# Rename of the per-token cumulative log-decay table shared by the DeltaNet gate phase and the DeltaNet scan

A Trainium2 kernel in raw Bass, reviewed for correctness before it was run.

## The reference

~~~python
import math
import jax, jax.numpy as jnp
from jax import lax
import numpy as np
D_MODEL = 1024
BATCH = 1
SEQ = 2048
DEPTH = 1
GDN_HEADS = 4
GDN_DK = 128
GDN_DV = 128
CONV_K = 4
CHUNK = 64
ATTN_HEADS = 8
ATTN_DH = 64
DILATED_PAIRS = ((128, 1), (512, 4), (2048, 16))
QBLK = 128
NUM_BUCKETS = 32
REL_MAX_DIST = 2048
N_GROUPS = 4
EXPERTS_PER_GROUP = 8
N_EXPERTS = N_GROUPS * EXPERTS_PER_GROUP
TOP_K = 2
D_EXPERT = 256
MOE_BLK = 128
EPS = 1e-6
NEG_INF = -1e30
GDN_QK_W = GDN_HEADS * GDN_DK
GDN_V_W = GDN_HEADS * GDN_DV
ATTN_W = ATTN_HEADS * ATTN_DH
MIX_W = GDN_V_W + ATTN_W
GDN_CONV_W = 2 * GDN_QK_W + GDN_V_W
IN_COLS = GDN_CONV_W + GDN_V_W + 2 * GDN_HEADS + 3 * ATTN_W
kernel_name = "hybrid_gdn_dilated_attn_hmoe_block"
def rmsnorm(x, g):
    xf = x.astype(jnp.float32)
    y = xf * lax.rsqrt(jnp.mean(xf * xf, axis=-1, keepdims=True) + EPS)
    return (y * g.astype(jnp.float32)).astype(x.dtype)
def l2norm(x):
    return x * lax.rsqrt(jnp.sum(x * x, axis=-1, keepdims=True) + EPS)
def causal_dwconv(x, w):
    k = w.shape[0]
    return lax.conv_general_dilated(
        x, w.astype(x.dtype)[:, None, :], window_strides=(1,), padding=[(k - 1, 0)],
        dimension_numbers=("NWC", "WIO", "NWC"), feature_group_count=x.shape[-1])
def t5_bucket(dist):
    max_exact = NUM_BUCKETS // 2
    d_f = jnp.maximum(dist, 1).astype(jnp.float32)
    large = max_exact + (jnp.log(d_f / max_exact) / math.log(REL_MAX_DIST / max_exact)
                         * (NUM_BUCKETS - max_exact)).astype(jnp.int32)
    large = jnp.minimum(large, NUM_BUCKETS - 1)
    return jnp.where(dist < max_exact, dist, large)
def gated_delta_rule(q, k, v, beta, g):
    bsz, seq, nh, dk = q.shape
    dv = v.shape[-1]
    n = seq // CHUNK
    def chunks(t):
        return t.reshape(bsz, n, CHUNK, nh, -1).transpose(0, 3, 1, 2, 4)
    q, k, v = chunks(q), chunks(k), chunks(v)
    beta = beta.reshape(bsz, n, CHUNK, nh).transpose(0, 3, 1, 2)
    G = jnp.cumsum(g.reshape(bsz, n, CHUNK, nh).transpose(0, 3, 1, 2), axis=-1)
    idx = jnp.arange(CHUNK)
    diff = G[..., :, None] - G[..., None, :]
    dec_incl = jnp.exp(jnp.where(idx[:, None] >= idx[None, :], diff, -jnp.inf))
    dec_strict = jnp.where(idx[:, None] > idx[None, :], dec_incl, 0.0)
    kb = k * beta[..., None]
    a_mat = jnp.einsum("bhnik,bhnjk->bhnij", kb, k) * dec_strict + jnp.eye(CHUNK, dtype=q.dtype)
    rhs = jnp.concatenate([v * beta[..., None], kb * jnp.exp(G)[..., None]], axis=-1)
    sol = lax.linalg.triangular_solve(a_mat, rhs, left_side=True, lower=True, unit_diagonal=True)
    u0, w = sol[..., :dv], sol[..., dv:]
    a_qk = jnp.einsum("bhnik,bhnjk->bhnij", q, k) * dec_incl
    qg = q * jnp.exp(G)[..., None]
    kg = k * jnp.exp(G[..., -1:] - G)[..., None]
    gl = jnp.exp(G[..., -1])
    def step(state, inp):
        u0_c, w_c, qg_c, kg_c, aqk_c, gl_c = inp
        u = u0_c - jnp.einsum("bhck,bhkv->bhcv", w_c, state)
        o = jnp.einsum("bhck,bhkv->bhcv", qg_c, state) + jnp.einsum("bhij,bhjv->bhiv", aqk_c, u)
        state = gl_c[..., None, None] * state + jnp.einsum("bhck,bhcv->bhkv", kg_c, u)
        return state, o
    xs = tuple(jnp.moveaxis(t, 2, 0) for t in (u0, w, qg, kg, a_qk, gl))
    s0 = jnp.zeros((bsz, nh, dk, dv), jnp.float32)
    _, o = lax.scan(step, s0, xs)
    return o.transpose(1, 0, 3, 2, 4).reshape(bsz, seq, nh, dv)
def dilated_branch(q, k, v, rel_bias, window, dil):
    bsz, seq, nh, dh = q.shape
    steps = window // dil
    L = seq // dil
    Lp = -(-L // QBLK) * QBLK
    nb = Lp // QBLK
    def to_sub(t):
        t = t.reshape(bsz, L, dil, nh, dh).transpose(0, 2, 1, 3, 4)
        t = jnp.pad(t, ((0, 0), (0, 0), (0, Lp - L), (0, 0), (0, 0)))
        return t.reshape(bsz, dil, nb, QBLK, nh, dh)
    def band(t):
        prev = jnp.pad(t, ((0, 0), (0, 0), (1, 0), (0, 0), (0, 0), (0, 0)))[:, :, :-1]
        return jnp.concatenate([prev, t], axis=3)
    qb = to_sub(q)
    kk, vv = band(to_sub(k)), band(to_sub(v))
    s = jnp.einsum("brnqhd,brnkhd->brnhqk", qb, kk) * (dh ** -0.5)
    qi = jnp.arange(QBLK)[:, None]
    kj = jnp.arange(2 * QBLK)[None, :]
    delta = qi + QBLK - kj
    in_win = (delta >= 0) & (delta <= steps)
    bias = rel_bias.astype(jnp.float32)[t5_bucket(jnp.maximum(delta, 0) * dil)]
    s = s + bias.transpose(2, 0, 1)
    key_pos = jnp.arange(nb)[:, None] * QBLK - QBLK + kj
    valid = in_win[None] & (key_pos >= 0)[:, None, :]
    s = jnp.where(valid[:, None], s, NEG_INF)
    m = jnp.max(s, axis=-1, keepdims=True)
    p = jnp.exp(s - m)
    den = jnp.sum(p, axis=-1)
    o = jnp.einsum("brnhqk,brnkhd->brnqhd", p, vv) / den.transpose(0, 1, 2, 4, 3)[..., None]
    lse = (m[..., 0] + jnp.log(den)).transpose(0, 1, 2, 4, 3)
    o = o.reshape(bsz, dil, Lp, nh, dh)[:, :, :L].transpose(0, 2, 1, 3, 4).reshape(bsz, seq, nh, dh)
    lse = lse.reshape(bsz, dil, Lp, nh)[:, :, :L].transpose(0, 2, 1, 3).reshape(bsz, seq, nh)
    return o, lse
def hybrid_mixer(h, w_in, w_conv, a_log, dt_bias, gdn_norm, attn_norm, w_out, rel_bias):
    bsz, seq, _ = h.shape
    f32 = jnp.float32
    p = h @ w_in
    s1 = GDN_CONV_W
    s2 = s1 + GDN_V_W
    s3 = s2 + GDN_HEADS
    s4 = s3 + GDN_HEADS
    qkv_a, z, b_raw, a_raw, qkv_b = p[..., :s1], p[..., s1:s2], p[..., s2:s3], p[..., s3:s4], p[..., s4:]
    qkv_a = jax.nn.silu(causal_dwconv(qkv_a, w_conv)).astype(f32)
    qa = l2norm(qkv_a[..., :GDN_QK_W].reshape(bsz, seq, GDN_HEADS, GDN_DK)) * (GDN_DK ** -0.5)
    ka = l2norm(qkv_a[..., GDN_QK_W:2 * GDN_QK_W].reshape(bsz, seq, GDN_HEADS, GDN_DK))
    va = qkv_a[..., 2 * GDN_QK_W:].reshape(bsz, seq, GDN_HEADS, GDN_DV)
    beta = jax.nn.sigmoid(b_raw.astype(f32))
    g = -jnp.exp(a_log.astype(f32)) * jax.nn.softplus(a_raw.astype(f32) + dt_bias.astype(f32))
    oa = gated_delta_rule(qa, ka, va, beta, g)
    oa = rmsnorm(oa, gdn_norm) * jax.nn.silu(z.astype(f32).reshape(bsz, seq, GDN_HEADS, GDN_DV))
    oa = oa.reshape(bsz, seq, GDN_V_W)
    qkv_b = qkv_b.astype(f32)
    qb = qkv_b[..., :ATTN_W].reshape(bsz, seq, ATTN_HEADS, ATTN_DH)
    kb = qkv_b[..., ATTN_W:2 * ATTN_W].reshape(bsz, seq, ATTN_HEADS, ATTN_DH)
    vb = qkv_b[..., 2 * ATTN_W:].reshape(bsz, seq, ATTN_HEADS, ATTN_DH)
    outs, lses = [], []
    for window, dil in DILATED_PAIRS:
        o_i, lse_i = dilated_branch(qb, kb, vb, rel_bias, window, dil)
        outs.append(o_i)
        lses.append(lse_i)
    wts = jax.nn.softmax(jnp.stack(lses, axis=-1), axis=-1)
    ob = jnp.sum(jnp.stack(outs, axis=-1) * wts[:, :, :, None, :], axis=-1)
    ob = rmsnorm(ob.reshape(bsz, seq, ATTN_W), attn_norm)
    y = jnp.concatenate([oa, ob], axis=-1).astype(h.dtype)
    return y @ w_out
def hierarchical_moe(h, w_rg, w_re, w_gate, w_up, w_down):
    bsz, seq, d = h.shape
    f32 = jnp.float32
    T = bsz * seq
    xt = h.reshape(T, d)
    xf = xt.astype(f32)
    gp = jax.nn.softmax(xf @ w_rg.astype(f32), axis=-1)
    gprob, gidx = lax.top_k(gp, 1)
    el = (xf @ w_re.astype(f32)).reshape(T, N_GROUPS, EXPERTS_PER_GROUP)
    el = jnp.take_along_axis(el, gidx[:, :, None], axis=1)[:, 0]
    eprob, eidx = lax.top_k(jax.nn.softmax(el, axis=-1), TOP_K)
    eprob = eprob / jnp.sum(eprob, axis=-1, keepdims=True)
    gates = gprob * eprob
    expert = gidx * EXPERTS_PER_GROUP + eidx
    A = T * TOP_K
    flat_e = expert.reshape(A).astype(jnp.int32)
    flat_tok = jnp.repeat(jnp.arange(T, dtype=jnp.int32), TOP_K)
    flat_w = gates.reshape(A)
    order = jnp.argsort(flat_e)
    se, stok, sw = flat_e[order], flat_tok[order], flat_w[order]
    counts = jax.ops.segment_sum(jnp.ones((A,), jnp.int32), flat_e, num_segments=N_EXPERTS)
    starts = jnp.cumsum(counts) - counts
    padded = (counts + MOE_BLK - 1) // MOE_BLK * MOE_BLK
    pends = jnp.cumsum(padded)
    pstarts = pends - padded
    dest = pstarts[se] + jnp.arange(A, dtype=jnp.int32) - starts[se]
    P = -(-A // MOE_BLK) * MOE_BLK + N_EXPERTS * MOE_BLK
    nblk = P // MOE_BLK
    buf_tok = jnp.zeros((P,), jnp.int32).at[dest].set(stok)
    buf_w = jnp.zeros((P,), f32).at[dest].set(sw)
    blk_start = jnp.arange(nblk, dtype=jnp.int32) * MOE_BLK
    blk_e = jnp.minimum(jnp.searchsorted(pends, blk_start, side="right"), N_EXPERTS - 1)
    xs = xt[buf_tok].reshape(nblk, MOE_BLK, d)
    def expert_block(args):
        xb, e = args
        hid = jax.nn.silu(xb @ w_gate[e]) * (xb @ w_up[e])
        return hid @ w_down[e]
    ys = lax.map(expert_block, (xs, blk_e)).reshape(P, d)
    out = jnp.zeros((T, d), ys.dtype).at[buf_tok].add(ys * buf_w[:, None].astype(ys.dtype))
    return out.reshape(bsz, seq, d)
def setup_inputs(seed: int = 0) -> dict:
    key = jax.random.key(seed)
    ks = jax.random.split(key, 22)
    f32 = jnp.float32
    D = D_MODEL
    def nrm(k, shape, scale):
        return jax.random.normal(k, shape, f32) * scale
    dt = jnp.exp(jax.random.uniform(ks[8], (DEPTH, GDN_HEADS), f32, math.log(1e-3), math.log(1e-1)))
    return {
        "x": nrm(ks[0], (BATCH, SEQ, D), 1.0),
        "c": nrm(ks[1], (BATCH, D), 1.0),
        "w_ada": nrm(ks[2], (DEPTH, D, 6 * D), 0.5 * D ** -0.5),
        "b_ada": nrm(ks[3], (DEPTH, 6 * D), 0.02),
        "norm_mix": 1.0 + nrm(ks[4], (DEPTH, D), 0.02),
        "w_in": nrm(ks[5], (DEPTH, D, IN_COLS), D ** -0.5),
        "w_conv": nrm(ks[6], (DEPTH, CONV_K, GDN_CONV_W), CONV_K ** -0.5),
        "a_log": jnp.log(jax.random.uniform(ks[7], (DEPTH, GDN_HEADS), f32, 1.0, 16.0)),
        "dt_bias": dt + jnp.log(-jnp.expm1(-dt)),
        "gdn_norm": 1.0 + nrm(ks[9], (DEPTH, GDN_DV), 0.02),
        "attn_norm": 1.0 + nrm(ks[10], (DEPTH, ATTN_W), 0.02),
        "w_out": nrm(ks[11], (DEPTH, MIX_W, D), MIX_W ** -0.5),
        "rel_bias": nrm(ks[12], (NUM_BUCKETS, ATTN_HEADS), 0.5),
        "norm_ffn": 1.0 + nrm(ks[13], (DEPTH, D), 0.02),
        "w_router_group": nrm(ks[14], (DEPTH, D, N_GROUPS), D ** -0.5),
        "w_router_expert": nrm(ks[15], (DEPTH, D, N_EXPERTS), D ** -0.5),
        "w_gate": nrm(ks[16], (DEPTH, N_EXPERTS, D, D_EXPERT), D ** -0.5),
        "w_up": nrm(ks[17], (DEPTH, N_EXPERTS, D, D_EXPERT), D ** -0.5),
        "w_down": nrm(ks[18], (DEPTH, N_EXPERTS, D_EXPERT, D), D_EXPERT ** -0.5),
        "norm_final": 1.0 + nrm(ks[19], (D,), 0.02),
    }
def reference(x, c, w_ada, b_ada, norm_mix, w_in, w_conv, a_log, dt_bias, gdn_norm, attn_norm,
              w_out, rel_bias, norm_ffn, w_router_group, w_router_expert, w_gate, w_up, w_down,
              norm_final):
    for l in range(DEPTH):
        mod = c @ w_ada[l] + b_ada[l]
        sh_a, sc_a, gt_a, sh_f, sc_f, gt_f = jnp.split(mod[:, None, :], 6, axis=-1)
        h = rmsnorm(x, norm_mix[l]) * (1.0 + sc_a) + sh_a
        x = x + gt_a * hybrid_mixer(h, w_in[l], w_conv[l], a_log[l], dt_bias[l], gdn_norm[l],
                                    attn_norm[l], w_out[l], rel_bias)
        h = rmsnorm(x, norm_ffn[l]) * (1.0 + sc_f) + sh_f
        x = x + gt_f * hierarchical_moe(h, w_router_group[l], w_router_expert[l], w_gate[l],
                                        w_up[l], w_down[l])
    return rmsnorm(x, norm_final)
_drawn_inputs = setup_inputs
def setup_inputs(seed=0):
    import zlib
    import numpy as np
    out = dict(_drawn_inputs(seed))
    spreads = {}
    factors = {'norm_mix': 3.374,
     'gdn_norm': 4.375,
     'attn_norm': 3.958,
     'norm_ffn': 2.683,
     'norm_final': 2.801}
    for name, (base, spread) in spreads.items():
        noise = np.random.default_rng([zlib.crc32(name.encode()), seed]).standard_normal(out[name].shape)
        drawn = base * np.exp(spread * noise) if base else spread * noise
        out[name] = __import__('jax').numpy.asarray(drawn.astype(out[name].dtype))
    for name, factor in factors.items():
        out[name] = (out[name] * factor).astype(out[name].dtype)
    return out
~~~

## The kernel before

This version passed the check below.

Parts that the change does not touch are left out, as marked.

~~~python
import concourse.bass as bass
from concourse import mybir
from contextlib import ExitStack, contextmanager
F32 = mybir.dt.float32
I32 = mybir.dt.int32
U32 = mybir.dt.uint32
ALU = mybir.AluOpType
ACT = mybir.ActivationFunctionType
AX = mybir.AxisListType
P = 128
T = 2048
NT = T // P
D = 1024
KD = D // P
EPS = 1e-6
NEG = -1e30
BANK = 512
GH = 4
GW = GH * P
CONV = 4
NCONV = 3 * GH
AH = 8
DH = 64
AW = AH * DH
BR = ((1, 16), (4, 4), (16, 1))
NB = len(BR)
BIAS_W = 384
NE = 32
NG = 4
EG = NE // NG
DE = 256
NBLK = (2 * T + NE * (P - 1)) // P
NTOK = 2 * GW + 8
C_ID = 0
C_UI = C_ID + P
C_US = C_UI + P
C_ONE = C_US + P
C_FLIP = C_ONE + P
C_NI = C_FLIP + P
C_PS = C_NI + P
C_L = C_PS + P
C_L1T = C_L + 7 * P
C_IOTA = C_L1T + P
C_BLK = C_IOTA + NE
C_TOK = C_BLK + NBLK
C_END = C_TOK + NT
def bucket_constants():
# ... lines 48 to 55 left out
    c[:, C_FLIP:C_FLIP + P] = r + k == P - 1
    c[:, C_NI:C_NI + P] = np.where(r <= k, 0, NEG)
    c[:, C_PS:C_PS + P] = np.where(r > k, 0, -NEG)
    for n in range(7):
        b = 1 << n
# ... lines 61 to 79 left out
class Chain:
    def __init__(self, eng, sem):
        self.eng, self.sem, self.base, self.n = eng, sem, 0, 0
    def __call__(self, ins):
        self.n += 1
        ins.then_inc(self.sem, 1)
        self.eng.wait_ge(self.sem, self.base + self.n)
    @contextmanager
# ... lines 88 to 99 left out
class Room:
# ... lines 101 to 109 left out
    def sb(self, name, shape, dt=F32):
        return self.ctx.enter_context(self.nc.sbuf_tensor(f"{self.tag}_{name}", shape, dt))
    def plain(self, name):
        self.sem_list.append(self.nc.alloc_semaphore(name=f"{self.tag}_{name}"))
# ... lines 114 to 130 left out
def adaln(nc, m, a):
    N = 6 * D // BANK // 2
    with Room(nc, "ada") as R:
# ... lines 134 to 150 left out
        with R.block() as block:
            @block.sync
            def _(sp):
                sp.dma_start(ct[:, :], a["c"]).then_inc(*c_in.inc)
                sp.dma_start(nrm[:, 0, :], row_bc(a["norm_mix"], D)).then_inc(*small_in.inc)
                sp.dma_start(nrm[:, 1, :], row_bc(a["norm_ffn"], D)).then_inc(*small_in.inc)
                sp.dma_start(m.cst[:, :], a["cst"]).then_inc(*small_in.inc)
                with sp.Fori(0, N) as i:
                    for b in range(2):
# ... lines 160 to 292 left out
def project_channels(nc, m, a):
    HIST = CONV - 1
    with Room(nc, "pc") as R:
# ... lines 296 to 309 left out
        RUNS = ((0, GH, True, True), (GH, GH // 2, True, False), (NCONV // 2, AW // P, False, False))
        with R.block() as block:
# ... lines 312 to 389 left out
            def _(dve):
# ... lines 391 to 395 left out
                for first, n, conv, norm in RUNS:
                    if not conv:
                        break
                    with link.loop(n, 2 * (3 + norm)) as j:
                        i = j + first
                        for b in range(2):
                            for g in range(4):
                                dve.wait_ge(*mm_read[g].n(2 * i + b + 1))
                            dve.wait_ge(*out[b].n(i))
                            link(nc.vector.tensor_scalar(cv[:, b, :], pre[:, b, 0:T], wc[:, bass.ds((2 * i + b) * CONV, 1)], None, ALU.mult))
                            for s in range(1, CONV):
                                ins = nc.vector.scalar_tensor_tensor(cv[:, b, :], pre[:, b, s:s + T], wc[:, bass.ds((2 * i + b) * CONV + s, 1)], cv[:, b, :], ALU.mult, ALU.add)
                                if s < CONV - 1:
                                    link(ins)
                            ins.then_inc(*cv_ready[b].inc)
                            if norm:
                                dve.wait_ge(*std_ready[b].n(i + 1))
                                link(nc.vector.reciprocal(rs[:, 0, :], rs[:, 0, :]))
                                nc.vector.tensor_tensor(cv[:, b, :], cv[:, b, :], rs[:, 0, :], ALU.mult).then_inc(*ready[b].inc)
def deltanet_gates(nc, m, a):
    N = NT * GH
    with Room(nc, "gg") as R:
        al = R.sb("al", [P, GH])
        dtb = R.sb("dtb", [P, GH])
        y = R.sb("y", [P, NT, GH])
        t = R.sb("t", [P, 3, NT, GH])
        small_in = R.sig("small_in", 16)
        y_ready, act_self, dve_self = R.sig("y_ready"), R.plain("act_self"), R.plain("dve_self")
        sp_ready, g_ready, sums_done, eg_ready, act_done = R.sig("sp_ready"), R.sig("g_ready"), R.sig("sums_done"), R.sig("eg_ready"), R.sig("act_done")
        diff_ready = R.sig("diff_ready")
        ps = m.ps
        ba = m.ba[:, :].rearrange("p (t n) -> p t n", n=8)
        last = ps[:, 1, 0:N]
        with R.block() as block:
            @block.sync
            def _(sp):
                sp.dma_start(al[:, :], row_bc(a["a_log"], GH)).then_inc(*small_in.inc)
                sp.dma_start(dtb[:, :], row_bc(a["dt_bias"], GH)).then_inc(*small_in.inc)
            @block.vector
            def _(dve):
                link = Chain(dve, dve_self)
                dve.wait_ge(*small_in.n(2))
                nc.vector.tensor_tensor(y[:, :, :], ba[:, :, GH:8], dtb[:, :].unsqueeze(1).to_broadcast([P, NT, GH]), ALU.add).then_inc(*y_ready.inc)
                dve.wait_ge(*sp_ready.n(1))
                link(nc.vector.scalar_tensor_tensor(y[:, :, :], y[:, :, :], 0.0, t[:, 1, :, :], ALU.max, ALU.add))
                nc.vector.scalar_tensor_tensor(m.g[:, :, :], y[:, :, :], -1.0, al[:, :].unsqueeze(1).to_broadcast([P, NT, GH]), ALU.mult, ALU.mult).then_inc(*g_ready.inc)
                dve.wait_ge(*sums_done.n(1))
                link(nc.vector.tensor_copy(m.gc[:, :], ps[:, 0, 0:N]))
                nc.vector.tensor_tensor(m.kdec[:, :], last, m.gc[:, :], ALU.subtract).then_inc(*diff_ready.inc)
                dve.wait_ge(*eg_ready.n(1))
                link(nc.vector.scalar_tensor_tensor(m.nbe[:, :], m.beta[:, :], -1.0, t[:, 2, :, :].rearrange("p t n -> p (t n)"), ALU.mult, ALU.mult))
            @block.scalar
            def _(act):
                link = Chain(act, act_self)
                act.wait_ge(*y_ready.n(1))
                link(nc.scalar.activation(m.beta[:, :].rearrange("p (t n) -> p t n", n=GH), ba[:, :, 0:GH], ACT.Sigmoid))
                link(nc.scalar.activation(al[:, :], al[:, :], ACT.Exp))
                link(nc.scalar.activation(t[:, 0, :, :], y[:, :, :], ACT.Abs))
                link(nc.scalar.activation(t[:, 0, :, :], t[:, 0, :, :], ACT.Exp, scale=-1.0))
                nc.scalar.activation(t[:, 1, :, :], t[:, 0, :, :], ACT.Ln, bias=1.0).then_inc(*sp_ready.inc)
                act.wait_ge(*diff_ready.n(1))
                link(nc.scalar.activation(m.kdec[:, :], m.kdec[:, :], ACT.Exp))
                link(nc.scalar.activation(m.sdec[:, :], last, ACT.Exp))
                nc.scalar.activation(t[:, 2, :, :].rearrange("p t n -> p (t n)"), m.gc[:, :], ACT.Exp).then_inc(*eg_ready.inc)
            @block.tensor
            def _(pe):
                pe.wait_ge(*g_ready.n(1))
                g = m.g[:, :, :].rearrange("p t n -> p (t n)")
                nc.tensor.matmul(ps[:, 0, 0:N], m.cst[:, C_UI:C_UI + P], g, start=True, stop=True)
                nc.tensor.matmul(ps[:, 1, 0:N], m.ones, g, start=True, stop=True).then_inc(*sums_done.inc)
def deltanet(nc, m, a):
    LEV = 7
    with Room(nc, "gd") as R:
        def pair(name):
            return R.sb(name, [P, 2, GW])
        qkv = R.sb("qkv", [P, 2, NCONV, P])
        z = pair("z")
        gu = pair("gu")
        d1, d2 = pair("d1"), pair("d2")
        qg, kg, vb = pair("qg"), pair("kg"), pair("vb")
        nt, dd, dt, yy = pair("nt"), pair("dd"), pair("dt"), pair("yy")
        r, u, o, o2 = pair("r"), pair("u"), pair("o"), pair("o2")
        st = R.sb("st", [P, 2, GH])
        state = R.sb("state", [P, GW])
        gain = R.sb("gain", [P, P])
        eps = R.sb("eps", [P, 1])
        ps = m.ps
        S = R.sigs
        gain_in = R.sig("gain_in", 16)
        state_set = R.sig("state_set")
        qkv_in, z_in = S("qkv_in", 2, 16), S("z_in", 2, 16)
        gu_ready, rows_done, dd_ready, dec_ready = S("gu_ready"), S("rows_done"), S("dd_ready"), S("dec_ready")
        erow_ready, qg_ready = S("erow_ready"), S("qg_ready")
        kk_done, kq_done, n_ready, aqk_ready = S("kk_done"), S("kq_done"), S("n_ready"), S("aqk_ready")
        kt_done, vt_done, kg_ready, vb_ready = S("kt_done"), S("vt_done"), S("kg_ready"), S("vb_ready")
        nt_done, nt_ready = S("nt_done"), S("nt_ready")
        d_ready, dt_ready = S("d_ready"), S("dt_ready")
        y_done, y_ready, zz_done, zt_done = S("y_done"), S("y_ready"), S("zz_done"), S("zt_done")
        ks_done, r_ready, u_done, u_ready = S("ks_done"), S("r_ready"), S("u_done"), S("u_ready")
        o_done, ds_done, s_ready, o_ready = S("o_done"), S("ds_done"), S("s_ready"), S("o_ready")
        osq_ready, std_ready, y_out_ready, out = S("osq_ready"), S("std_ready"), S("y_out_ready"), S("out", 2, 16)
        dve_self, pool_self = R.plain("dve_self"), R.plain("pool_self")
        ID4 = m.ident.unsqueeze(1).to_broadcast([P, GH, P])
        def c4(col):
            return m.cst[:, col:col + P].unsqueeze(1).to_broadcast([P, GH, P])
        def h4(ap):
            return ap.rearrange("p (h n) -> p h n", h=GH)
        def hs(h):
            return slice(h * P, (h + 1) * P)
        with R.block() as block:
# ... lines 506 to 535 left out
            def _(pe):
                def heads(bank, lhs, rhs, done=None, **kw):
                    for h in range(GH):
                        last = nc.tensor.matmul(ps[:, bank, hs(h)], lhs(h), rhs(h), start=True, stop=True)
                    last.then_inc(*done.inc)
                def q(b, h):
# ... lines 542 to 545 left out
                with pe.Fori(0, NT // 2) as i:
                    for b in range(2):
                        B = 4 * b
# ... lines 549 to 555 left out
                        for h in range(GH):
                            last = nc.tensor.transpose(ps[:, B + 3, hs(h)], k(b, h), m.ident)
                        last.then_inc(*kt_done[b].inc)
                    for b in range(2):
                        B = 4 * b
                        pe.wait_ge(*n_ready[b].n(i + 1))
                        for h in range(GH):
                            last = nc.tensor.transpose(ps[:, B + 1, hs(h)], yy[:, b, hs(h)], m.ident)
                        last.then_inc(*nt_done[b].inc)
                        pe.wait_ge(*kg_ready[b].n(i + 1))
                        for h in range(GH):
                            last = nc.tensor.transpose(ps[:, B + 3, hs(h)], qkv[:, b, 2 * GH + h, :], m.ident)
                        last.then_inc(*vt_done[b].inc)
                    for l in range(1, LEV):
                        for b in range(2):
                            B = 4 * b
# ... lines 572 to 576 left out
                            pe.wait_ge(*d_ready[b].n((LEV - 1) * i + l))
                            heads(B, lambda h: nt[:, b, hs(h)], lambda h: dd[:, b, hs(h)], y_done[b])
                        for b in range(2):
                            B = 4 * b
                            pe.wait_ge(*y_ready[b].n((LEV - 1) * i + l))
                            pe.wait_ge(*dt_ready[b].n(LEV * i + l))
                            if l < LEV - 1:
                                heads(B + 1, lambda h: dt[:, b, hs(h)], lambda h: yy[:, b, hs(h)], zz_done[b])
                            heads(B + 2, lambda h: yy[:, b, hs(h)], lambda h: dt[:, b, hs(h)], zt_done[b])
                    for b in range(2):
                        B = 4 * b
                        pe.wait_ge(*s_ready[1 - b].n(i + b))
                        heads(B + 1, lambda h: k(b, h), lambda h: state[:, hs(h)], ks_done[b])
                        pe.wait_ge(*r_ready[b].n(i + 1))
                        pe.wait_ge(*dt_ready[b].n(LEV * i + LEV))
                        heads(B + 2, lambda h: dt[:, b, hs(h)], lambda h: r[:, b, hs(h)], u_done[b])
                        pe.wait_ge(*u_ready[b].n(i + 1))
                        pe.wait_ge(*qg_ready[b].n(i + 1))
                        heads(B + 3, lambda h: kg[:, b, hs(h)], lambda h: u[:, b, hs(h)], ds_done[b])
                        for h in range(GH):
                            nc.tensor.matmul(ps[:, B, hs(h)], qg[:, b, hs(h)], state[:, hs(h)], start=True, stop=False)
                            last = nc.tensor.matmul(ps[:, B, hs(h)], d2[:, b, hs(h)], u[:, b, hs(h)], start=False, stop=True)
                        last.then_inc(*o_done[b].inc)
            @block.scalar
            def _(act):
                with act.Fori(0, NT // 2) as i:
                    for b in range(2):
                        B = 4 * b
                        act.wait_ge(*rows_done[b].n(i + 1))
                        act.wait_ge(*dd_ready[b].n(i + 1))
                        act.wait_ge(*o_done[b].n(i))
                        nc.scalar.activation(qg[:, b, :], ps[:, B, :], ACT.Exp).then_inc(*erow_ready[b].inc)
                        nc.scalar.activation(d1[:, b, :], d1[:, b, :], ACT.Exp, scale=-1.0).then_inc(*dec_ready[b].inc)
                        nc.scalar.activation(d2[:, b, :], d2[:, b, :], ACT.Exp).then_inc(*dec_ready[b].inc)
                        act.wait_ge(*kt_done[b].n(i + 1))
                        act.wait_ge(*ds_done[b].n(i))
                        for h in range(GH):
                            ins = nc.scalar.activation(kg[:, b, hs(h)], ps[:, B + 3, hs(h)], ACT.Copy, scale=m.kdec[:, bass.ds((2 * i + b) * GH + h, 1)])
                        ins.then_inc(*kg_ready[b].inc)
                    for b in range(2):
                        B = 4 * b
                        act.wait_ge(*nt_done[b].n(i + 1))
                        nc.scalar.copy(nt[:, b, :], ps[:, B + 1, :]).then_inc(*nt_ready[b].inc)
                        act.wait_ge(*vt_done[b].n(i + 1))
                        for h in range(GH):
                            ins = nc.scalar.activation(vb[:, b, hs(h)], ps[:, B + 3, hs(h)], ACT.Copy, scale=m.beta[:, bass.ds((2 * i + b) * GH + h, 1)])
                        ins.then_inc(*vb_ready[b].inc)
                    for b in range(2):
                        B = 4 * b
                        act.wait_ge(*u_done[b].n(i + 1))
                        nc.scalar.copy(u[:, b, :], ps[:, B + 2, :]).then_inc(*u_ready[b].inc)
                        act.wait_ge(*o_done[b].n(i + 1))
                        act.wait_ge(*out[b].n(i))
                        nc.scalar.activation(o[:, b, :], ps[:, B, :], ACT.Copy, scale=float(P) ** -0.5).then_inc(*o_ready[b].inc)
                        act.wait_ge(*osq_ready[b].n(i + 1))
                        nc.scalar.activation(st[:, b, :], st[:, b, :], ACT.Sqrt, bias=eps[:, :], scale=1.0 / P).then_inc(*std_ready[b].inc)
            @block.vector
            def _(dve):
                link = Chain(dve, dve_self)
                link(nc.vector.memset(eps[:, :], EPS))
                nc.vector.memset(state[:, :], 0.0).then_inc(*state_set.inc)
                dve.wait_ge(*gain_in.n(1))
                with link.loop(NT // 2, 2 * 6) as i:
                    def per_head(tab, h):
                        return tab[:, bass.ds(b * GH + 2 * GH * i + h, 1)]
                    for b in range(2):
                        B = 4 * b
                        dve.wait_ge(*rows_done[b].n(i + 1))
                        dve.wait_ge(*aqk_ready[b].n(i))
                        dve.wait_ge(*o_done[b].n(i))
                        for h in range(GH):
                            nc.vector.scalar_tensor_tensor(d1[:, b, hs(h)], ps[:, B, hs(h)], per_head(m.gc, h), m.cst[:, C_PS:C_PS + P], ALU.subtract, ALU.add)
                            ins = nc.vector.scalar_tensor_tensor(d2[:, b, hs(h)], ps[:, B, hs(h)], per_head(m.gc, h), m.cst[:, C_NI:C_NI + P], ALU.subtract, ALU.add)
                        ins.then_inc(*dd_ready[b].inc)
                    for b in range(2):
                        B = 4 * b
                        dve.wait_ge(*dec_ready[b].n(2 * i + 1))
                        dve.wait_ge(*kk_done[b].n(i + 1))
                        for h in range(GH):
                            ins = nc.vector.scalar_tensor_tensor(yy[:, b, hs(h)], ps[:, B + 1, hs(h)], per_head(m.beta, h), d1[:, b, hs(h)], ALU.mult, ALU.mult)
                        ins.then_inc(*n_ready[b].inc)
                        dve.wait_ge(*dec_ready[b].n(2 * i + 2))
                        dve.wait_ge(*kq_done[b].n(i + 1))
                        nc.vector.tensor_tensor(d2[:, b, :], d2[:, b, :], ps[:, B + 2, :], ALU.mult).then_inc(*aqk_ready[b].inc)
                    for b in range(2):
                        dve.wait_ge(*n_ready[b].n(i + 1))
                        link(nc.vector.tensor_tensor(h4(dd[:, b, :]), h4(yy[:, b, :]), c4(C_L), ALU.mult))
                        nc.vector.tensor_tensor(h4(dd[:, b, :]), ID4, h4(dd[:, b, :]), ALU.subtract).then_inc(*d_ready[b].inc)
                        dve.wait_ge(*nt_ready[b].n(i + 1))
                        link(nc.vector.tensor_tensor(h4(dt[:, b, :]), h4(nt[:, b, :]), c4(C_L1T), ALU.mult))
                        nc.vector.tensor_tensor(h4(dt[:, b, :]), ID4, h4(dt[:, b, :]), ALU.subtract).then_inc(*dt_ready[b].inc)
                    for l in range(1, LEV):
                        for b in range(2):
                            B = 4 * b
                            dve.wait_ge(*y_done[b].n((LEV - 1) * i + l))
                            nc.vector.tensor_tensor(h4(yy[:, b, :]), ps[:, B, :].rearrange("p (h n) -> p h n", h=GH), c4(C_L + l * P), ALU.mult).then_inc(*y_ready[b].inc)
                        for b in range(2):
                            B = 4 * b
                            if l < LEV - 1:
                                dve.wait_ge(*zz_done[b].n((LEV - 2) * i + l))
                                dve.wait_ge(*d_ready[b].n((LEV - 1) * i + l))
                                nc.vector.tensor_tensor(dd[:, b, :], dd[:, b, :], ps[:, B + 1, :], ALU.subtract).then_inc(*d_ready[b].inc)
                            dve.wait_ge(*zt_done[b].n((LEV - 1) * i + l))
                            dve.wait_ge(*dt_ready[b].n(LEV * i + l))
                            nc.vector.tensor_tensor(dt[:, b, :], dt[:, b, :], ps[:, B + 2, :], ALU.subtract).then_inc(*dt_ready[b].inc)
                    for b in range(2):
                        B = 4 * b
                        dve.wait_ge(*ks_done[b].n(i + 1))
                        dve.wait_ge(*vb_ready[b].n(i + 1))
                        for h in range(GH):
                            ins = nc.vector.scalar_tensor_tensor(r[:, b, hs(h)], ps[:, B + 1, hs(h)], per_head(m.nbe, h), vb[:, b, hs(h)], ALU.mult, ALU.add)
                        ins.then_inc(*r_ready[b].inc)
                        dve.wait_ge(*ds_done[b].n(i + 1))
                        dve.wait_ge(*o_done[b].n(i + 1))
                        for h in range(GH):
                            ins = nc.vector.scalar_tensor_tensor(state[:, hs(h)], state[:, hs(h)], per_head(m.sdec, h), ps[:, B + 3, hs(h)], ALU.mult, ALU.add)
                        ins.then_inc(*s_ready[b].inc)
                        dve.wait_ge(*o_ready[b].n(i + 1))
                        link(nc.vector.tensor_tensor(o2[:, b, :], o[:, b, :], o[:, b, :], ALU.mult))
# ... lines 696 to 703 left out
def bias_tables(nc, m, a):
    with Room(nc, "bt") as R:
# ... lines 706 to 713 left out
        with R.block() as block:
# ... lines 715 to 726 left out
            def _(pe):
# ... lines 728 to 731 left out
                for n in range(NB):
                    pe.wait_ge(*read.n(n))
                    for h in range(0, AH, 2):
                        last = nc.tensor.matmul(ps[:, 4 + h // 2, :], m.cst[:, C_FLIP:C_FLIP + P], flip[:, n, h:h + 2, :].rearrange("p h k -> p (h k)"), start=True, stop=True)
                    last.then_inc(*done.inc)
            @block.vector
# ... lines 738 to 745 left out
def attention(nc, m, a):
    RUNS = (
# ... lines 748 to 753 left out
    STEPS = AH // 2
    UNITS = NB * NT
# ... lines 756 to 763 left out
    with Room(nc, "at") as R:
# ... lines 765 to 777 left out
        with R.block() as block:
# ... lines 779 to 869 left out
            def _(act):
                for u0, branch, times, types, first in RUNS:
                    dil = BR[branch][0]
                    for i in turns(act, times):
                        for j, before in enumerate(types):
                            b, n, n2 = numbers(u0, i, j, len(types))
                            lo = 0 if before else P
                            for s in range(STEPS):
                                e, c = s % 2, n2 + s // 2
                                act.wait_ge(*max_ready[e].n(c + 1))
                                for h in range(2):
                                    at = AW + 2 * s + h
                                    ins = nc.scalar.activation(p[:, e, h, lo:], p[:, e, h, lo:], ACT.Exp, bias=o[:, b, at:at + 1], accum_out=o[:, b, at + AH:at + AH + 1])
                                ins.then_inc(*p_ready[e].inc)
                                act.wait_ge(*pt_done[e].n(c + 1))
                                act.wait_ge(*pv_done[e].n(c))
# ... lines 886 to 905 left out
def mix_out(nc, m, a):
    OW = AW + 2 * AH
    with Room(nc, "mo") as R:
# ... lines 909 to 926 left out
        S = R.sigs
        w_in, eps_set = R.sig("w_in", 16), R.sig("eps_set")
        tile_in = S("tile_in", 2, 16)
        diff_ready, exp_ready, sum_ready, sq_ready, y_ready = S("diff_ready"), S("exp_ready"), S("sum_ready"), S("sq_ready"), S("y_ready")
        yt_done, yt_ready, w_done = S("yt_done"), S("yt_ready"), S("w_done")
        x2_ready, xsq_ready, h_ready = S("x2_ready"), S("xsq_ready"), S("h_ready")
# ... lines 933 to 936 left out
        with R.block() as block:
# ... lines 938 to 985 left out
            def _(dve):
# ... lines 987 to 989 left out
                def put_together(b, q):
# ... lines 991 to 993 left out
                    link(nc.vector.tensor_tensor(lo[:, b, :], lo[:, b, :], low[:, 2, :], ALU.min))
                    nc.vector.tensor_tensor(wt[:, b, :, :], lo[:, b, :].unsqueeze(1).to_broadcast([P, NB, AH]), low, ALU.subtract).then_inc(*diff_ready[b].inc)
                    dve.wait_ge(*exp_ready[b].n(q + 1))
                    link(nc.vector.tensor_tensor(ws[:, b, :, :], wt[:, b, :, :], o[:, b, :, AW + AH:OW], ALU.mult))
# ... lines 998 to 1000 left out
                    for n in range(NB):
                        on = o[:, b, n, 0:AW].rearrange("p (h d) -> p h d", h=AH)
                        ins = nc.vector.tensor_tensor(on, on, wt[:, b, n, :].unsqueeze(2).to_broadcast([P, AH, DH]), ALU.mult)
                    link(ins)
                    link(nc.vector.tensor_tensor(o[:, b, 0, 0:AW], o[:, b, 0, 0:AW], o[:, b, 1, 0:AW], ALU.add))
                    nc.vector.tensor_tensor(o[:, b, 0, 0:AW], o[:, b, 0, 0:AW], o[:, b, 2, 0:AW], ALU.add).then_inc(*sum_ready[b].inc)
# ... lines 1007 to 1020 left out
                PT, RS = 9, 3
# ... lines 1022 to 1031 left out
            def _(act):
# ... lines 1033 to 1035 left out
                def put_together(b, q):
                    act.wait_ge(*diff_ready[b].n(q + 1))
                    nc.scalar.activation(wt[:, b, :, :], wt[:, b, :, :], ACT.Exp).then_inc(*exp_ready[b].inc)
                    act.wait_ge(*sum_ready[b].n(q + 1))
                    link(nc.scalar.activation(junk[:, 0:AW], o[:, b, 0, 0:AW], ACT.Square, accum_out=ss[:, b, 0:1]))
# ... lines 1041 to 1074 left out
def route(nc, m, a):
    LW = NG + NE
    BIG = 64.0
    with Room(nc, "ro") as R:
# ... lines 1079 to 1111 left out
        def iota(n):
            return m.cst[:, C_IOTA:C_IOTA + n].unsqueeze(1).to_broadcast([P, NT, n])
        with R.block() as block:
            @block.sync
# ... lines 1116 to 1122 left out
            def _(dve):
                link = Chain(dve, dve_self)
                V = nc.vector
# ... lines 1126 to 1132 left out
                link(V.tensor_reduce(gm[:, :], gl, AX.X, ALU.max))
                V.tensor_tensor(eg[:, :, :], gl, over(gm[:, :], NG), ALU.subtract).then_inc(*gsub_ready.inc)
                first_of(gone[:, :, :], gl, gm[:, :], NG)
                dve.wait_ge(*gexp_ready.n(1))
                link(V.tensor_reduce(gs[:, :], eg[:, :, :], AX.X, ALU.add))
                link(V.tensor_scalar(gone[:, :, :], gone[:, :, :], -NEG, NEG, ALU.mult, ALU.add))
                for g in range(NG):
                    ins = V.tensor_tensor(el[:, :, g * EG:(g + 1) * EG], lg[:, :, NG + g * EG:NG + (g + 1) * EG], gone[:, :, g:g + 1].to_broadcast([P, NT, EG]), ALU.add)
                link(ins)
                for n in range(2):
                    link(V.tensor_reduce(mx[:, n, :], el[:, :, :], AX.X, ALU.max))
# ... lines 1144 to 1146 left out
                V.tensor_tensor(both[:, :, :], hot[:, 0, :, :], hot[:, 1, :, :], ALU.add).then_inc(*both_ready.inc)
                V.tensor_tensor(e2[:, :], mx[:, 1, :], mx[:, 0, :], ALU.subtract).then_inc(*esub_ready.inc)
                dve.wait_ge(*eexp_ready.n(1))
                link(V.scalar_tensor_tensor(gs[:, :], e2[:, :], 1.0, gs[:, :], ALU.add, ALU.mult))
# ... lines 1151 to 1160 left out
                link(V.tensor_tensor_scan(ends[:, :], m.ones[:, 0:NE], pad[:, :], 0.0, ALU.mult, ALU.add))
                link(V.tensor_tensor(pad[:, :], ends[:, :], pad[:, :], ALU.subtract))
                link(V.tensor_tensor(el[:, :, :], ps[:, 0, :].rearrange("p (t e) -> p t e", e=NE), carry[:, 0:NT, :], ALU.add))
                link(V.tensor_tensor(el[:, :, :], el[:, :, :], pad[:, :].unsqueeze(1).to_broadcast([P, NT, NE]), ALU.add))
# ... lines 1165 to 1171 left out
                link(V.scalar_tensor_tensor(destf[:, :, :], pos[:, :, :], float(NBLK), destf[:, :, :], ALU.mult, ALU.add))
                link(V.tensor_copy(toki[:, :], m.cst[:, C_TOK:C_TOK + NT]))
                V.tensor_copy(pos[:, :, :], destf[:, :, :]).then_inc(*pos_ready.inc)
                link(V.tensor_tensor(cmp[:, :, :], m.cst[:, C_BLK:C_BLK + NBLK].unsqueeze(2).to_broadcast([P, NBLK, NE]), ends[:, :].unsqueeze(1).to_broadcast([P, NBLK, NE]), ALU.is_ge))
                link(V.tensor_reduce(bef[:, :], cmp[:, :, :], AX.X, ALU.add))
                link(V.tensor_scalar(bef[:, :], bef[:, :], float(NE - 1), None, ALU.min))
                link(V.tensor_copy(m.blk_e[:, :], bef[:, :]))
            @block.scalar
            def _(act):
                act.wait_ge(*gsub_ready.n(1))
                nc.scalar.activation(eg[:, :, :], eg[:, :, :], ACT.Exp).then_inc(*gexp_ready.inc)
                act.wait_ge(*esub_ready.n(1))
                nc.scalar.activation(e2[:, :], e2[:, :], ACT.Exp).then_inc(*eexp_ready.inc)
            @block.tensor
            def _(pe):
                pe.wait_ge(*both_ready.n(1))
                rows = both[:, :, :].rearrange("p t e -> p (t e)")
                nc.tensor.matmul(ps[:, 0, :], m.cst[:, C_US:C_US + P], rows, start=True, stop=True)
                nc.tensor.matmul(ps[:, 1, :], m.ones, rows, start=True, stop=True).then_inc(*ranks_done.inc)
            @block.gpsimd
# ... lines 1192 to 1201 left out
def experts(nc, m, a):
    with Room(nc, "ex") as R:
# ... lines 1204 to 1213 left out
        S = R.sigs
# ... lines 1215 to 1328 left out
def finish(nc, m, a):
    with Room(nc, "fi") as R:
# ... lines 1331 to 1338 left out
        S = R.sigs
# ... lines 1340 to 1344 left out
        N = NT // 2
        with R.block() as block:
# ... lines 1347 to 1383 left out
            def _(dve):
                link = Chain(dve, dve_self)
                V = nc.vector
                V.memset(eps[:, :], EPS).then_inc(*eps_set.inc)
                dve.wait_ge(*gain_in.n(1))
                def take_idx(t, b):
                    V.tensor_copy(idx[:, b, :], m.dest[:, :, bass.ds(t, 1)].rearrange("p n a -> p (n a)")).then_inc(*idx_ready[b].inc)
                def pair(i, ahead):
                    for b in range(2):
                        dve.wait_ge(*scaled[b].n(i + 1))
                        dve.wait_ge(yg_in[b], i * 32 + 32)
                        if ahead:
                            take_idx(2 * i + 2 + b, b)
                        dve.wait_ge(*out[b].n(i))
                        link(V.scalar_tensor_tensor(o[:, b, :], yg[:, b, 1, :], m.gate[:, 1, bass.ds(2 * i + b, 1)], yg[:, b, 0, :], ALU.mult, ALU.add))
                        link(V.tensor_tensor(o[:, b, :], o[:, b, :], gate, ALU.mult))
                        dve.wait_ge(*x_in[b].n(i + 1))
                        V.tensor_tensor(o[:, b, :], o[:, b, :], x[:, b, :], ALU.add).then_inc(*sum_ready[b].inc)
                    for b in range(2):
                        dve.wait_ge(*sq_ready[b].n(i + 1))
                        link(V.reciprocal(ss[:, b:b + 1], ss[:, b:b + 1]))
                        V.scalar_tensor_tensor(o[:, b, :], o[:, b, :], ss[:, b:b + 1], gain[:, :], ALU.mult, ALU.mult).then_inc(*o_ready[b].inc)
                take_idx(0, 0)
                take_idx(1, 1)
                with link.loop(N - 1, 6) as i:
                    pair(i, True)
                pair(N - 1, False)
class Shared:
    pass
def attention_part(nc, m, a):
    with nc.sbuf_tensor("bias", [P, NB, AH, 2 * P], F32) as m.bias:
        bias_tables(nc, m, a)
        attention(nc, m, a)
PHASES = (adaln, project_tokens, project_channels, deltanet_gates, deltanet, attention_part, mix_out, route, experts, finish)
def block_kernel(nc, a, out):
    m = Shared()
    m.NCH = NCONV + 2 * AW // P
    m.out = out
    with ExitStack() as ctx:
        def sb(name, shape, dt=F32):
            return ctx.enter_context(nc.sbuf_tensor(name, shape, dt))
        def dram(name, shape, dt=F32):
            return nc.dram_tensor(name, shape, dt, kind="Internal").ap()
        m.cst = sb("cst", [P, C_END])
        m.mod = sb("mod", [P, 6 * D])
        m.rstd = sb("rstd", [P, NT])
        m.ba = sb("ba", [P, NT * 8])
        m.g = sb("g", [P, NT, GH])
        m.gc = sb("gc", [P, NT * GH])
        m.beta, m.nbe = sb("beta", [P, NT * GH]), sb("nbe", [P, NT * GH])
        m.kdec, m.sdec = sb("kdec", [P, NT * GH]), sb("sdec", [P, NT * GH])
        m.lg = sb("lg", [P, NT * (NG + NE)])
        m.gate = sb("gate", [P, 2, NT])
        m.dest = sb("dest", [P, 2, NT], I32)
        m.blk_e = sb("blk_e", [P, NBLK], I32)
        m.slot_tok = sb("slot_tok", [P, NBLK], I32)
        m.ps = ctx.enter_context(nc.psum_tensor("ps", [P, 8, BANK], F32))
        m.ident, m.ones = m.cst[:, C_ID:C_ID + P], m.cst[:, C_ONE:C_ONE + P]
        m.z_d = dram("z_d", [NT, P, GW])
        m.v_d = dram("v_d", [NT, P, AW])
        m.y_d = dram("y_d", [NT, P, GW])
        m.bias_d = dram("bias_d", [AH, NB * BIAS_W])
        m.o_d = dram("o_d", [NB, NT, P, AW + 2 * AH])
        m.x2_d = dram("x2_d", [NT, P, D])
        m.h_d = dram("h_d", [NT, P, D])
        m.slot_tok_d = dram("slot_tok_d", [P, NBLK], I32)
        m.ys_d = dram("ys_d", [NBLK, P, D])
        m.ch_d = dram("ch_d", [m.NCH, P, T])
        with ExitStack() as early:
            m.ht = early.enter_context(nc.sbuf_tensor("ht", [P, KD, T], F32))
            for phase in PHASES[:3]:
                phase(nc, m, a)
        for phase in PHASES[3:]:
            phase(nc, m, a)
def kernel(**inputs):
    import numpy as np
    import concourse.bacc as bacc
    from concourse import mybir as _mybir
    from concourse.bass_utils import run_bass_kernel_spmd as run
    def chunks(w):
        return np.moveaxis(w.reshape(*w.shape[:-2], w.shape[-2] // P, P, w.shape[-1]), -3, -2)
    x = {k: np.asarray(v) for k, v in inputs.items()}
    w_in = x["w_in"][0]
    s1 = NCONV * P
    s2, s3 = s1 + GW, s1 + GW + 2 * GH
    w_conv = x["w_conv"][0]
    cst, bucket_one, bucket_off = bucket_constants()
    arrays = {
        "x": x["x"].reshape(NT, P, D),
        "c": x["c"].reshape(KD, P).T,
        "w_ada": chunks(x["w_ada"][0]).reshape(P, KD, 6 * D // BANK, BANK).transpose(2, 0, 1, 3),
        "b_ada": x["b_ada"],
        "norm_mix": x["norm_mix"], "norm_ffn": x["norm_ffn"], "norm_final": x["norm_final"],
        "gdn_norm": x["gdn_norm"], "attn_norm": x["attn_norm"],
        "a_log": x["a_log"], "dt_bias": x["dt_bias"], "rel_bias": x["rel_bias"],
# ... lines 1479 to 1484 left out
        "w_down": chunks(x["w_down"][0]),
        "cst": cst, "bucket_one": bucket_one, "bucket_off": bucket_off,
    }
    arrays = {k: np.ascontiguousarray(v) for k, v in arrays.items()}
    nc = bacc.Bacc("TRN2", target_bir_lowering=False, num_devices=1)
    aps = {k: nc.dram_tensor(f"in_{k}", v.shape, _mybir.dt.from_np(v.dtype), kind="ExternalInput").ap() for k, v in arrays.items()}
    out = nc.dram_tensor("out_0", (NT, P, D), F32, kind="ExternalOutput").ap()
# ... lines 1492 to 1495 left out
~~~

## The change

The table of within-tile cumulative log decays gets a name that says what it holds: `m.gc` becomes `m.gsum`. The gate phase fills it from the triangular matmul and derives the key decay and `nbe` from it. The scan phase then subtracts it per head when it builds the decay matrices. Shape, dtype, place of allocation, engines and synchronisation stay as they were.

~~~diff
--- before.py
+++ after.py
@@ -439,10 +439,10 @@
                 dve.wait_ge(*sp_ready.n(1))
                 link(nc.vector.scalar_tensor_tensor(y[:, :, :], y[:, :, :], 0.0, t[:, 1, :, :], ALU.max, ALU.add))
                 nc.vector.scalar_tensor_tensor(m.g[:, :, :], y[:, :, :], -1.0, al[:, :].unsqueeze(1).to_broadcast([P, NT, GH]), ALU.mult, ALU.mult).then_inc(*g_ready.inc)
                 dve.wait_ge(*sums_done.n(1))
-                link(nc.vector.tensor_copy(m.gc[:, :], ps[:, 0, 0:N]))
-                nc.vector.tensor_tensor(m.kdec[:, :], last, m.gc[:, :], ALU.subtract).then_inc(*diff_ready.inc)
+                link(nc.vector.tensor_copy(m.gsum[:, :], ps[:, 0, 0:N]))
+                nc.vector.tensor_tensor(m.kdec[:, :], last, m.gsum[:, :], ALU.subtract).then_inc(*diff_ready.inc)
                 dve.wait_ge(*eg_ready.n(1))
                 link(nc.vector.scalar_tensor_tensor(m.nbe[:, :], m.beta[:, :], -1.0, t[:, 2, :, :].rearrange("p t n -> p (t n)"), ALU.mult, ALU.mult))
             @block.scalar
             def _(act):
@@ -455,9 +455,9 @@
                 nc.scalar.activation(t[:, 1, :, :], t[:, 0, :, :], ACT.Ln, bias=1.0).then_inc(*sp_ready.inc)
                 act.wait_ge(*diff_ready.n(1))
                 link(nc.scalar.activation(m.kdec[:, :], m.kdec[:, :], ACT.Exp))
                 link(nc.scalar.activation(m.sdec[:, :], last, ACT.Exp))
-                nc.scalar.activation(t[:, 2, :, :].rearrange("p t n -> p (t n)"), m.gc[:, :], ACT.Exp).then_inc(*eg_ready.inc)
+                nc.scalar.activation(t[:, 2, :, :].rearrange("p t n -> p (t n)"), m.gsum[:, :], ACT.Exp).then_inc(*eg_ready.inc)
             @block.tensor
             def _(pe):
                 pe.wait_ge(*g_ready.n(1))
                 g = m.g[:, :, :].rearrange("p t n -> p (t n)")
@@ -644,10 +644,10 @@
                         dve.wait_ge(*rows_done[b].n(i + 1))
                         dve.wait_ge(*aqk_ready[b].n(i))
                         dve.wait_ge(*o_done[b].n(i))
                         for h in range(GH):
-                            nc.vector.scalar_tensor_tensor(d1[:, b, hs(h)], ps[:, B, hs(h)], per_head(m.gc, h), m.cst[:, C_PS:C_PS + P], ALU.subtract, ALU.add)
-                            ins = nc.vector.scalar_tensor_tensor(d2[:, b, hs(h)], ps[:, B, hs(h)], per_head(m.gc, h), m.cst[:, C_NI:C_NI + P], ALU.subtract, ALU.add)
+                            nc.vector.scalar_tensor_tensor(d1[:, b, hs(h)], ps[:, B, hs(h)], per_head(m.gsum, h), m.cst[:, C_PS:C_PS + P], ALU.subtract, ALU.add)
+                            ins = nc.vector.scalar_tensor_tensor(d2[:, b, hs(h)], ps[:, B, hs(h)], per_head(m.gsum, h), m.cst[:, C_NI:C_NI + P], ALU.subtract, ALU.add)
                         ins.then_inc(*dd_ready[b].inc)
                     for b in range(2):
                         B = 4 * b
                         dve.wait_ge(*dec_ready[b].n(2 * i + 1))
@@ -1428,9 +1428,9 @@
         m.mod = sb("mod", [P, 6 * D])
         m.rstd = sb("rstd", [P, NT])
         m.ba = sb("ba", [P, NT * 8])
         m.g = sb("g", [P, NT, GH])
-        m.gc = sb("gc", [P, NT * GH])
+        m.gsum = sb("gsum", [P, NT * GH])
         m.beta, m.nbe = sb("beta", [P, NT * GH]), sb("nbe", [P, NT * GH])
         m.kdec, m.sdec = sb("kdec", [P, NT * GH]), sb("sdec", [P, NT * GH])
         m.lg = sb("lg", [P, NT * (NG + NE)])
         m.gate = sb("gate", [P, 2, NT])
~~~

## The check

The check is the build for the chip, then a run in the instruction-level simulator with its race detector on. The run must end, and the outputs must be finite and agree with the reference within bounds. The ways it can end:

A. it passes
B. a data race: two accesses to the same memory (SBUF, PSUM or DRAM) that nothing orders, a PSUM bank conflict among them
C. a semaphore race: a wait that different increments can meet, or an increment or clear that is not ordered with a wait and can change what the wait sees
D. deadlock or hang: instructions wait on each other for ever, whether the build finds the cycle, the simulator stops, or the run times out
E. NaN or inf turns up in an output or on the way
F. wrong values: finite, but they differ from the reference by more than the check allows
G. a read of memory that was never written or still holds another tile's data, or an access out of bounds
H. the build refuses the kernel: no space, an operand or instruction that the hardware rules do not allow, or a check of the builder such as low-precision accumulation
I. the chip stops the program with an error

## The review, before the run

**What differs.** Six lines change, and in each only the attribute or tensor name does. They are the allocation, the copy out of PSUM, the `kdec` subtract, the ScalarE `Exp` and the two `scalar_tensor_tensor` lines in the scan. Operands, ops, slices and `then_inc` targets match the old lines token for token.

**Missed uses (main risk).** A leftover `m.gc` would raise an AttributeError on `Shared` while the kernel is built. Every visible use has moved: three in `deltanet_gates`, two in `deltanet`, one in `block_kernel`. The least visible place is the omitted block at lines 506 to 535 of `deltanet`, where `gu` is probably filled.
- The scan subtracts the table from `ps[:, B, hs(h)]`, which must therefore hold the row-broadcast cumulative sum.
- That sum needs raw gates times the upper-triangular mask in `gu`, so the natural source there is `m.g`, whose name is unchanged.
- The omitted DVE tail at 696 to 703 belongs to the output norm, which uses `st`, `gain` and `z`.

**Name collision.** The tensor name is now `"gsum"`. Room tensors are named `f"{self.tag}_{name}"`, so none is a bare `gsum`. The shared SBUF and DRAM names in `block_kernel` contain no `gsum`, and `route` has only a local `gs` and a semaphore `gsub_ready`. No other `m.gsum` attribute is set in the shown code.

**Space and layout.** The allocation is still `[P, NT * GH]`, 64 fp32 or 256 bytes per partition, at the same position in the sequence. SBUF use and the addresses of later tensors should not move.

**Order in the gate phase.**
- PE writes banks 0 and 1, and the second matmul raises `sums_done`. PE matmuls complete in order, so one increment covers both banks.
- DVE waits on `sums_done.n(1)`. The copy into `gsum` goes through `link`, so the same-engine read in the `kdec` subtract is ordered behind it.
- The subtract raises `diff_ready`, and ScalarE waits on it before `Exp` of `kdec`, of `last` and of `gsum`. ScalarE therefore reads bank 1 only after DVE has finished with it, so there is no PSUM collision.
- `eg_ready` orders the read of `t[:, 2]` for `nbe`. `m.beta` was written earlier through ScalarE's `link`.
- The subtract takes one PSUM input (`last`) and one SBUF input, as before.

**Semaphore counts.** In this phase `sums_done`, `diff_ready` and `eg_ready` each get one increment for one wait. The link count in `deltanet_gates` stays at three on DVE. In the scan, the two edited lines carry no `link`, so `link.loop(NT // 2, 2 * 6)` still matches its body. `dd_ready[b]` still rises once per trip, on the last `d2` instruction.

**Order in the scan.** `gsum` is only read there, after the gate phase's block has ended. `d1` and `d2` keep their waits on `rows_done[b].n(i + 1)`, `aqk_ready[b].n(i)` and `o_done[b].n(i)`.

**Indices.** `per_head` takes column `b * GH + 2 * GH * i + h`. With i up to 7, b = 1 and h = 3, that is 4 + 56 + 3 = 63, the last of 64 columns. Each column is written by the full-width copy, so there is no unwritten read.

**Numerics.** `d1` still pairs with `C_PS` and `scale=-1.0`, and `d2` with `C_NI`. The signs and masks were not swapped during the edit. Values should match the version that passed.

**Least trust.** The omitted lines of `deltanet`, only because a stale name there could not be seen.

Chances: A 96%, B 0.5%, C 0.3%, D 0.3%, E 0.3%, F 0.6%, G 0.5%, H 1.3%, I 0.2%.

Forecast: A.

## The result

The version passed the check.

## Why

The change only renames. The attribute `m.gc` becomes `m.gsum`, and the SBUF tensor name "gc" becomes "gsum", in six lines. Engine, op, slices, operand order and `then_inc` target on each line are the same as in the version before, which passed. The pass therefore rests on the rename being complete, on the new name being free, and on the order that the old lines already gave.

**Completeness.** `Shared` is an empty class, so `m` has only the attributes that were set on it. A leftover `m.gc` on any line that runs while the program is built would raise an AttributeError. The run got through the build, so no such use remained on that path, the lines left out included.

**A free name.** Tensors of a room are named `f"{self.tag}_{name}"`. The new one is a bare "gsum" made in `block_kernel`, and no other bare name printed there equals it. `route` has `gsub_ready` and a local `gs`, which are different names.

**Space.** `sb("gsum", [P, NT * GH])` keeps shape, dtype and place in the sequence: 16 * 4 = 64 fp32 columns, 256 bytes per partition.

**The copy and the subtract.** `link(nc.vector.tensor_copy(m.gsum[:, :], ps[:, 0, 0:N]))` waits for its own increment before the subtract reads `m.gsum` on the same engine.
- Without `link` nothing would order that read. The Trainium skill's "VectorE: DVE Perf Modes" says that back-to-back order on this engine does not make a read after a write safe. Not run.
- The copy also leaves the subtract with one PSUM input, `last`. With bank 0 read directly it would have two, and "PSUM — Partial Sum Buffer" of the Trainium skill says the second is then read as zeros. Not run.

**PSUM banks in the gate phase.** PE writes banks 0 and 1, and the second matmul raises `sums_done`. DVE waits on `sums_done.n(1)`. ScalarE touches bank 1 only after `act.wait_ge(*diff_ready.n(1))`, and the subtract that raises `diff_ready` is DVE's last access to that bank. If the increment had moved up to the copy, ScalarE could read bank 1 while DVE still did. ScalarE's `Exp` of `kdec` could then also run into the subtract that writes `kdec`. Not run.

**The scan.** `m.gsum` is only read there. `per_head` picks column `b * GH + 2 * GH * i + h`. The highest is 4 + 8 * 7 + 3 = 63 of 64, and the full-width copy wrote every column.
- `d1` and `d2` keep `rows_done`, `aqk_ready` and `o_done`.
- The last `d2` instruction still raises `dd_ready[b]` once per trip. ScalarE waits for it before it reads bank B or rewrites `d1` and `d2`.
- Neither edited line calls `link`, so the count in `link.loop(NT // 2, 2 * 6)` is not touched.

**Values.** `gsum` is still subtracted from what `ps[:, B, hs(h)]` holds, with `C_PS` for `d1` and `C_NI` for `d2`, and ScalarE still applies `scale=-1.0` to `d1` alone. Had the edit put `m.g` in place of `m.gsum` in the scan, the lines there would have read from single-token log decays instead of sums, in a 3-D tensor whose tile dimension `per_head` would index with a flat column number. Not run.

**What the evidence does not settle.** The diff touches no left-out line, so the pass also shows that no left-out line that runs in the build named `m.gc`, before the change or after it. The pass does not show what the left-out lines of `deltanet` do instead, such as what fills `gu`. Nor does it show how near the outputs came to the bounds of the check.

## On a chip

No run on a chip is shown. Going by the code, the rename adds no instruction and no access, so it should add no risk on the chip beyond that of the version before.

## The review in hindsight

The forecast of A was right. What decided it was the opening comparison, "Operands, ops, slices and `then_inc` targets match the old lines token for token", joined to the count of uses: three in `deltanet_gates`, two in `deltanet`, one in `block_kernel`. That narrowed the question to a stale or clashing name, and the build would expose a stale one.

The review then checked the things a rename could still disturb: the bare tensor name against the `{self.tag}_{name}` scheme, the allocation's size and position, and the top column, 63 of 64. It also followed the `link` on the copy and the `diff_ready` wait that guards bank 1, and these are among the lines that keep the phase ordered.

Its remark on the left-out block, that `gu` is probably filled from `m.g`, was put forward as likely, and the run does not confirm it. The conclusion that no stale `m.gc` was in the way did hold. No real flaw is to be named.

## What to carry to other kernels

For a rename of a shared buffer, compare old and new lines token by token. Then look for a leftover use of the old name and for a clash with the new one, both as an attribute and as a tensor name. A leftover use of an attribute that is no longer set on an empty holder class stops the build if its line runs then, whereas a swap to another existing buffer of similar name can build and give wrong numbers, so check which table each reader needs. Confirm too that the allocation kept its size and place, and that no wait or increment moved along with the edited lines.
